# A change to a kernel

A Trainium2 kernel in raw Bass. Each change is traced through the code before it is run; then its result is given, and at the end why.

## The inputs

From the reference program:

~~~python
D_MODEL = 1024
BATCH = 1
SEQ = 256
DEPTH = 1
D_MIX = D_MODEL
LRU_WIDTH = D_MIX // 4
LRU_BLOCKS = 4
LRU_CONV = 4
LRU_C = 8.0
HG_HEADS = 4
HG_DK = 64
HG_DV = 64
HG_CHUNK = 64
ATT_HEADS = 8
ATT_HD = 64
MOBA_BLOCK = 256
MOBA_TOPK = 3
Q_BLOCK = 64
D_FF = 4 * D_MODEL
EPS = 1e-6
NEG = -1e30
TINY = 1e-30
SPLITS = (LRU_WIDTH, LRU_WIDTH,
          HG_HEADS * HG_DK, HG_HEADS * HG_DK, HG_HEADS * HG_DV, HG_HEADS * HG_DV,
          ATT_HEADS * ATT_HD, ATT_HEADS * ATT_HD, ATT_HEADS * ATT_HD)
D_IN = sum(SPLITS)
D_OUT_CAT = LRU_WIDTH + HG_HEADS * HG_DV + ATT_HEADS * ATT_HD
GLA_HEADS = 4
GLA_DK = 128
GLA_DV = 256
GLA_RANK = 16
GLA_TAU = 16.0
GLA_CHUNK = 64
GLA_QK = GLA_HEADS * GLA_DK
GLA_V = GLA_HEADS * GLA_DV
SGU_GROUPS = 8
SGU_CH = D_MODEL // SGU_GROUPS
SGU_W = SGU_GROUPS * SGU_CH
SGU_CHUNK = 128
PEER_HEADS = 8
PEER_NKEYS = 128
PEER_NEXP = PEER_NKEYS * PEER_NKEYS
PEER_DQ = 256
PEER_TOPK = 16
PEER_BLOCK = 128
IN_WIDTH = sum(IN_SIZES)
def setup_inputs(seed=0):
    out = dict(first_inputs(seed))
    for name, value in second_inputs(seed + 1).items():
        if name != "x":
            out[name + "_2"] = value
    return out
def setup_inputs(seed=0):
    import zlib
    import numpy as np
    out = dict(_drawn_inputs(seed))
    spreads = {}
    factors = {'lru_ba': 8.0,
     'lru_bx': 8.0,
     'hg_norm_w': 4.724,
     'lru_out_norm': 2.936,
     'b_ada_2': 4.011,
     'norm1_w_2': 8.0,
     'b_alpha_2': 8.0,
     'gla_norm_w_2': 8.0,
     'sgu_ln_w_2': 8.0,
     'sgu_ln_b_2': 8.0,
     'sgu_b_2': 8.0,
     'norm2_w_2': 8.0,
     'peer_w_q_2': 8.0,
     'peer_keys1_2': 8.0,
     'peer_keys2_2': 8.0,
     'peer_down_2': 8.0,
     'peer_up_2': 8.0,
     'final_norm_w_2': 2.818}
    for name, (base, spread) in spreads.items():
        noise = np.random.default_rng([zlib.crc32(name.encode()), seed]).standard_normal(out[name].shape)
        drawn = base * np.exp(spread * noise) if base else spread * noise
        out[name] = __import__('jax').numpy.asarray(drawn.astype(out[name].dtype))
    for name, factor in factors.items():
        out[name] = (out[name] * factor).astype(out[name].dtype)
    return out
~~~

## The kernel

This version passes the check below. Parts that the changes do not touch are left out, as marked.

~~~python
import concourse.bass as bass
from concourse import mybir
from concourse.alu_op_type import AluOpType as ALU
from contextlib import ExitStack
import numpy as np
F32 = mybir.dt.float32
F32R = mybir.dt.float32r
U32 = mybir.dt.uint32
BF16 = mybir.dt.bfloat16
ACT = mybir.ActivationFunctionType
AX = mybir.AxisListType
P = 128
D = 1024
T = 256
# ... lines 15 to 18 left out
NEXP_ROWS = 128
R = 4
N_IN_F, N_IN_M, N_WOUT, N_FFN, N_IN2_F, N_IN2_M, N_WOUT2, N_WQ, N_PEER = 8, 8, 8, 32, 8, 48, 8, 16, NEXP_ROWS
# ... lines 22 to 25 left out
T_FFN = T_WOUT + N_WOUT
# ... lines 27 to 30 left out
T_PEER = T_WQ + N_WQ
T_UP = T_PEER + N_PEER
T_END = T_UP + N_PEER
HALF = N_PEER // 2
# ... lines 35 to 43 left out
    before = GROUPS[:GROUPS.index(group)]
# ... lines 45 to 65 left out
    before = GROUPS[:GROUPS.index(group)]
# ... lines 67 to 107 left out
def build(nc, x, stream, ada, cols, rows, lru_w, hgmask, causal, alibi, iota, walr, wup, sguw, keys, out):
    ctx = ExitStack()
    with ctx:
# ... lines 111 to 113 left out
        def S(name):
            if name not in sems:
                sems[name] = ctx.enter_context(nc.semaphore(name))
            return sems[name]
# ... lines 118 to 123 left out
        uh = sb("uh", [P, 2, T], F32R)
        ul = sb("ul", [P, 2, T], F32R)
# ... lines 126 to 130 left out
        arena = sb("arena", [P, 32768])
# ... lines 132 to 140 left out
        def take(n, *dims):
            a = arena[:, top[0]:top[0] + n]
# ... lines 143 to 183 left out
        adar2 = arena[:, shared + 4096:shared + 8192].rearrange("p (r n) -> p r n", r=R)
# ... lines 185 to 208 left out
        eqs = arena[:, 16640:16640 + 8 * 16 * NPAIR].rearrange("p (a b) -> p a b", b=NPAIR)
# ... lines 210 to 224 left out
        units3 = arena[:, :].rearrange("p (n t) -> p n t", t=T)
        fin_t = arena[:, 2048:4096].rearrange("p (a d) -> p a d", a=TT)
        fin_g = arena[:, 4096:5120]
        fin_w = arena[:, 5120:6144]
        fin_o = arena[:, 6144:8192].rearrange("p (a d) -> p a d", a=TT)
        last_sq = arena[:, 8192:10240].rearrange("p (a d) -> p a d", a=TT)
        bank = [ctx.enter_context(nc.psum_tensor(f"bank{i}", [P, 512], F32)) for i in range(8)]
# ... lines 232 to 235 left out
        def c_(name, j=None, n=1):
            a, b = COLS[name]
            return col[:, a:b] if j is None else col[:, a + j:a + j + n]
# ... lines 239 to 250 left out
        def _(sp):
            def tile(slot, row, free):
                if free is not None:
# ... lines 254 to 268 left out
            def ada_tile(n, row=None, free=None):
                if free is None and n >= R:
                    free = n - R + 1
                if free is not None:
                    sp.wait_ge(ada_used, free)
                src = ada[n * P:(n + 1) * P, :] if row is None else ada[bass.ds(row, P), :]
                sp.dma_start((adar if n < ADA_FIRST else adar2)[:, n % R, :], src).then_inc(ada_full[n % R], 16)
# ... lines 276 to 287 left out
            first = T_FFN + 10
            with sp.Fori(0, 6) as i:
                for u in range(R):
                    for n in (first + 2 * u, first + 2 * u + 1):
# ... lines 292 to 295 left out
            for n in range(first + 48, T_IN2_F + 8):
# ... lines 297 to 306 left out
            with sp.Fori(0, (T_WOUT2 + 4 - T_IN2_F - 8) // R) as i:
# ... lines 308 to 332 left out
            with sp.Fori(0, (T_UP + HALF - T_WQ) // R - 1) as i:
                for u in range(R):
                    tile(u, i * (R * P) + (T_WQ + 8 + R + u) * P, i * R + (T_WQ + 8 + u + 1))
            sp.wait_ge(S("weighted"), 2 + N_PEER // 2)
            sp.dma_start(xs[:, :], x_spill).then_inc(S("last_in"), 16)
            sp.wait_ge(S("u_lo"), HALF)
            sp.dma_start(fin_g, g_spill).then_inc(S("last_in"), 16)
            sp.dma_start(fin_w, rows[:, 4 * D:5 * D].to_broadcast([P, D])).then_inc(S("last_in"), 16)
            with sp.Fori(0, (T_END - T_UP - HALF - 8) // R) as i:
                for u in range(R):
                    tile(u, i * (R * P) + (T_UP + HALF + 8 + u) * P, i * R + (T_UP + HALF + 8 - R + u + 1))
# ... lines 344 to 351 left out
        def _(pool):
            def lo(slot, count):
                pool.wait_ge(hi_done, count)
                nc.gpsimd.tensor_tensor(wlo[:, slot, :], raw[:, slot, :], whi[:, slot, :].bitcast(F32),
                                        ALU.subtract).then_inc(lo_done, 1)
            def los(a, b):
                with pool.Fori(0, (b - a) // R) as i:
# ... lines 359 to 363 left out
            def rs(name, tt=None):
                a = 2 * (RS_AT + SS[name])
                return st[:, a:a + 2] if tt is None else st[:, a + tt:a + tt + 1]
# ... lines 367 to 419 left out
        def _(act):
            def hi(slot, group, used):
                act.wait_ge(raw_full[slot], group * 16 + 16)
                if used is not None:
                    act.wait_ge(tile_used, used)
                nc.scalar.activation(whi[:, slot, :], raw[:, slot, :], ACT.Copy).then_inc(hi_done, 1)
            def his(a, b):
                with act.Fori(0, (b - a) // R) as i:
# ... lines 428 to 437 left out
            def sums(src, tt, n, scratch, dst, done):
                nc.scalar.activation(scratch[:, tt, 0:n], src, ACT.Square, accum_out=dst[:, tt:tt + 1])\
# ... lines 440 to 442 left out
            def upper_among(group, gains, banks):
                for b in banks:
                    act.wait_ge(acc_ready, acc_filled(group, b))
                    for j in range(2):
                        k = 2 * b + j
                        last = nc.scalar.activation(xh[:, k, :], bank[T_BANKS[b]][:, j * T:(j + 1) * T], ACT.Copy,
                                                    scale=gains[:, k:k + 1])
                    last.then_inc(S("turned_hi"), 1)
            def upper(group, gains=None, first=0, banks=range(4)):
                for b in banks:
                    act.wait_ge(acc_ready, acc_filled(group, b))
                    if gains is None:
                        last = nc.scalar.activation(xh[:, 2 * b:2 * b + 2, :],
                                                    bank[first + b][:, :].rearrange("p (a t) -> p a t", a=2), ACT.Copy)
                    else:
                        for k, src in halves(b):
                            last = nc.scalar.activation(xh[:, k, :], src, ACT.Copy, scale=gains[:, k:k + 1])
                    last.then_inc(S("turned_hi"), 1)
            def upper_shifted(group, gains, shifts, n_affine, at):
                for pair in range(2):
                    act.wait_ge(acc_ready, acc_filled(group, 2 * pair + 1))
                    for k, src in halves(2 * pair + 1, at):
                        own(nc.scalar.activation(src, src, ACT.Identity, scale=gains[:, k:k + 1], bias=shifts[:, k:k + 1]))
                    act.wait_ge(S("affine"), n_affine + pair + 1)
                    own.sync()
                    for b in (2 * pair, 2 * pair + 1):
                        nc.scalar.activation(xh[:, 2 * b:2 * b + 2, :],
                                             bank[at[b]][:, :].rearrange("p (a t) -> p a t", a=2), ACT.Copy)\
# ... lines 471 to 473 left out
            upper("mix_T", c_("mix"), banks=(0, 1))
            hi(1, 0, None)
            upper("mix_T", c_("mix"), banks=(2, 3))
# ... lines 477 to 487 left out
            nc.scalar.activation(xc, bank[1][:, :].rearrange("p (a b) -> p a b", a=2), ACT.Copy)\
# ... lines 489 to 542 left out
            def head_pT(h):
# ... lines 544 to 546 left out
                nc.scalar.activation(pT[:, h % 2, :], bank[3 if h < 6 else h - 2][:, 0:384], ACT.Copy).then_inc(S("a_pT"), 1)
            def y_upper(b):
                act.wait_ge(acc_ready, acc_filled("y_T", b))
                for j in range(2):
                    k = 2 * b + j
                    last = nc.scalar.activation(xh[:, k, :], bank[Y_BANKS[b]][:, j * T:(j + 1) * T], ACT.Copy,
# ... lines 553 to 600 left out
            def unit(slot, n):
# ... lines 602 to 605 left out
                nc.scalar.activation(uh[:, slot, :], u_, ACT.Square)
                nc.scalar.activation(u_, u_, ACT.Square).then_inc(S("ffn_act"), 1)
            def units(base, count):
                def his_of(i, n0):
                    for n in (base + 3 + n0 * 2, base + 4 + n0 * 2):
                        hi(n % R, i + n // R if i is not None else n // R,
                           i * R + (n + 1 - R) if i is not None else n + 1 - R)
# ... lines 613 to 616 left out
                with act.Fori(0, (count - 2) // 2) as j:
# ... lines 618 to 630 left out
            for tt in range(TT):
                act.wait_ge(S("in2_sq"), 2 * tt + 2)
                act.wait_ge(S("roots"), rooted(f"in2{tt}"))
                nc.scalar.activation(xn[:, tt, 512:1024], bank[2 * tt + 1][:, :], ACT.Copy, scale=rs("n1", tt))\
# ... lines 635 to 638 left out
            def read_out(group, tiles_end, dst, func, sum_to=None):
                for b in range(4):
# ... lines 641 to 644 left out
                    extra = {} if sum_to is None else dict(accum_out=sum_to[:, b:b + 1])
# ... lines 646 to 660 left out
            own.sync()
            nc.scalar.activation(t1, t1, ACT.Ln, bias=1.0).then_inc(S("z_ln"), 1)
            his(T_IN2_M + 16 + 3, T_IN2_M + 24 + 3)
            act.wait_ge(S("g_diff"), 1)
            nc.scalar.activation(t2, t1, ACT.Exp, scale=1.0 / 16)
            nc.scalar.activation(t3, t1, ACT.Exp, scale=-1.0 / 16).then_inc(S("g_dec"), 1)
            act.wait_ge(S("g_diffx"), 1)
            nc.scalar.activation(t1[:, :, 0:P], t1[:, :, 0:P], ACT.Exp, scale=-1.0 / 16)
            nc.scalar.activation(t1[:, :, P:T], tG[:, :, P:T], ACT.Exp, scale=1.0 / 16).then_inc(S("g_dec"), 1)
            his(T_IN2_M + 24 + 3, T_IN2_M + 32 + 3)
            act.wait_ge(S("r_out"), 4)
            nc.scalar.activation(xn, mr, ACT.Sigmoid).then_inc(S("r_sig"), 1)
            his(T_IN2_M + 32 + 3, T_IN2_M + 40 + 3)
            read_out("m_ga", T_IN2_M + 40, mga, ACT.Sigmoid)
            act.wait_ge(S("r_gated"), 1)
            act.wait_ge(S("gla_o"), 1)
            for tt in range(TT):
                for h in range(4):
                    nc.scalar.activation(xn[:, tt, h * T:(h + 1) * T],
                                         bank[4 + 2 * tt + h // 2][:, (h % 2) * T:(h % 2 + 1) * T], ACT.Square,
                                         accum_out=gss[:, 4 * tt + h:4 * tt + h + 1]).then_inc(S("gla_ss"), 1)
            upper_of(T_IN2_M + 40 + 3, T_WOUT2 + 2)
            for b in range(3):
                act.wait_ge(acc_ready, acc_filled("m_gb", b))
                nc.scalar.activation(bank[b][:, :], bank[b][:, :], ACT.Sigmoid).then_inc(S("gb_out"), 1)
            upper_of(T_WOUT2 + 2, T_WOUT2 + 3)
            act.wait_ge(tile_used, T_IN2_M + 48)
            nc.scalar.activation(bank[3][:, :], bank[3][:, :], ACT.Sigmoid).then_inc(S("gb_out"), 1)
            upper("merged_T", first=4)
            upper_of(T_WOUT2 + 3, T_WQ)
            upper_of(T_WQ, T_WQ + 1)
            act.wait_ge(S("x3_done"), 2)
            sums(xres[:, 0, :], 0, D, xn, s_(SS["n2"]), S("squares"))
            upper_of(T_WQ + 1, T_WQ + 2)
            for b in (2, 3):
                act.wait_ge(S("x3_done"), b + 1)
                half = slice((b % 2) * 512, (b % 2 + 1) * 512)
                nc.scalar.activation(xn[:, 1, half], xres[:, 1, half], ACT.Square, accum_out=in2_sq[:, b:b + 1])\
                    .then_inc(S("wq_sq"), 1)
            act.wait_ge(S("wq_sq"), 2)
            act.wait_ge(S("roots"), rooted("wq1"))
            nc.scalar.activation(xn[:, 1, 512:1024], xres[:, 1, 512:1024], ACT.Copy, scale=rs("n2", 1))\
                .then_inc(S("wq_right"), 1)
            act.wait_ge(S("gain_set"), 2)
            upper_shifted("wq_T", gain[:, 8:16], mod[:, 16:24], 2, range(4))
            upper_of(T_WQ + 2, T_WQ + R)
            his(T_WQ + R, T_PEER + R)
            act.wait_ge(S("spilled"), 32)
            def expert_units(c, i):
                k = i * R if i is not None else 0
                if c < HALF:
                    act.wait_ge(tile_used, k + (T_PEER + c + 1))
                else:
# ... lines 714 to 719 stand in the diff
            EXP_AT = 44
            with act.Fori(0, EXP_AT // R) as i:
                for u in range(R):
                    expert_units(u, i)
            act.wait_ge(S("top_shift"), 1)
            nc.scalar.activation(tg, tg, ACT.Exp).then_inc(S("top_exp"), 1)
            with act.Fori(0, (HALF - EXP_AT) // R) as i:
# ... lines 727 to 735 stand in the diff
                    act.wait_ge(tile_used, k + (T_UP + c + 1 - R))
                if not (c == 0 and i is None):
                    act.wait_ge(S("u_lo"), k + c)
                src = arena[:, c * T:(c + 1) * T] if i is None else arena[:, bass.ds(i * (R * T) + c * T, T)]
                nc.scalar.activation(xh[:, c % R, :], src, ACT.Copy)
                nc.scalar.activation(bank[5][:, 0:T], src, ACT.Copy).then_inc(S("u_hi"), 1)
# ... lines 742 to 750 stand in the diff
                    expert_upper(R + u, i)
            act.wait_ge(S("weighted"), 2 + N_PEER // 2)
            with act.Fori(0, HALF // R - 1) as i:
                for u in range(R):
                    expert_upper(HALF + u, i)
            for c in range(N_PEER - R, N_PEER):
                expert_upper(c, None, ahead=c + 2 < N_PEER)
            for b in range(4):
                act.wait_ge(S("x4_done"), b + 1)
                at = (b // 2, slice((b % 2) * 512, (b % 2 + 1) * 512))
                nc.scalar.activation(last_sq[:, at[0], at[1]], xres[:, at[0], at[1]], ACT.Square,
                                     accum_out=in2_sq[:, b:b + 1]).then_inc(S("last_sq"), 1)
                if b == 1:
                    act.wait_ge(S("fin_weighted"), 2)
                    act.wait_ge(S("roots"), rooted("last0"))
                    nc.scalar.activation(fin_o[:, 0, :], fin_t[:, 0, :], ACT.Copy, scale=rs("out", 0))\
                        .then_inc(S("out_first"), 1)
            act.wait_ge(S("fin_weighted"), 4)
            act.wait_ge(S("roots"), rooted("last1"))
            nc.scalar.activation(fin_o[:, 1, 512:1024], fin_t[:, 1, 512:1024], ACT.Copy, scale=rs("out", 1))\
                .then_inc(S("out_right"), 1)
        @block.tensor
        def _(pe):
            def f_tile(slot, count, dst, turned=None, ks=range(KC)):
                pe.wait_ge(lo_done, count)
                for k in ks:
                    if turned and k % 2 == 0:
                        pe.wait_ge(S("turned_lo"), turn(turned, 4, k // 2 + 1))
                    h_, l_ = whi[:, slot, k * P:(k + 1) * P], wlo[:, slot, k * P:(k + 1) * P]
                    nc.tensor.matmul(dst, h_, xh[:, k, :], start=(k == 0), stop=False)
                    nc.tensor.matmul(dst, h_, xl[:, k, :], start=False, stop=False)
                    last = nc.tensor.matmul(dst, l_, xh[:, k, :], start=False, stop=(k == KC - 1))
                if KC - 1 in ks:
                    last.then_inc(tile_used, 1)
            def first_two(base, turned, between):
                for ks in (range(KC // 2), range(KC // 2, KC)):
                    for n in (base, base + 1):
                        f_tile_wide(n % R, n + 1, bank[4 + n % 2][:, :], turned, ks)
                        if ks[0] == 0:
                            between(n - base)
            def f_tile_wide(slot, count, dst, turned=None, ks=range(KC)):
                pe.wait_ge(lo_done, count)
                for k in ks:
                    if turned and k % 2 == 0:
                        pe.wait_ge(S("turned_lo"), turn(turned, 4, k // 2 + 1))
                    h_, l_ = whi[:, slot, k * P:(k + 1) * P], wlo[:, slot, k * P:(k + 1) * P]
                    if k < KC - 1:
                        nc.tensor.matmul(dst, h_, xhl[:, :, k, :], start=(k == 0), stop=False)
                        nc.tensor.matmul(dst[:, 0:T], l_, xh[:, k, :], start=False, stop=False)
                    else:
                        nc.tensor.matmul(dst[:, 0:T], l_, xh[:, k, :], start=False, stop=False)
                        nc.tensor.matmul(dst, h_, xhl[:, :, k, :], start=False, stop=True).then_inc(tile_used, 1)
            def m_tile(slot, count, ah, al, group=None, start=False, final=False, banks=range(4),
                       used=True):
                pe.wait_ge(lo_done, count)
                start = start or group is not None
                for b in banks:
                    tt, half = b // 2, b % 2
                    cs = slice(half * 512, (half + 1) * 512)
                    ts = slice(tt * P, (tt + 1) * P)
                    if group is not None:
                        name, n = acc_freed(group, b)
                        pe.wait_ge(S(name), n)
                    nc.tensor.matmul(bank[b][:, :], ah[:, ts], whi[:, slot, cs], start=start, stop=False)
                    nc.tensor.matmul(bank[b][:, :], ah[:, ts], wlo[:, slot, cs], start=False, stop=False)
                    last = nc.tensor.matmul(bank[b][:, :], al[:, ts], whi[:, slot, cs], start=False, stop=final)
                    if used and b == banks[-1]:
                        last.then_inc(tile_used, 1)
                    elif final:
                        last.then_inc(acc_ready, 1)
            def m_group(a, group, turned=None, before=lambda k: None, within={}):
                for k in range(KC):
# ... lines 823 to 825 left out
                    def part(**kw):
                        m_tile((a + k) % R, a + k + 1, xh[:, k, :], xl[:, k, :], group if k == 0 else None,
                               final=(k == KC - 1), **kw)
                    if k in within:
                        part(banks=(0, 1), used=False)
                        within[k]()
                        part(banks=(2, 3))
                    else:
                        part()
            def m_group_by_banks(a, group, late, turned=None, before=lambda k: None, within={}, ahead=lambda b, k: None,
                                 order=range(4)):
                def tile(k, **kw):
                    m_tile((a + k) % R, a + k + 1, xh[:, k, :], xl[:, k, :], final=(k == KC - 1), **kw)
                for k in range(KC - late):
# ... lines 840 to 843 left out
                    if k in within:
                        tile(k, banks=(0, 1), used=False, **kw)
                        within[k]()
                        tile(k, banks=(2, 3), **kw)
                    else:
                        tile(k, **kw)
                for b in order:
                    for k in range(KC - late, KC):
# ... lines 852 to 854 left out
                        tile(k, banks=(b,), used=b == 3)
            def turn_of(group, src, ready, tt, bs):
                for b in bs:
# ... lines 858 to 862 left out
                    for j in range(2):
                        k = 2 * b + j
                        last = nc.tensor.transpose(bank[turn_bank(group, b)][:, j * T + tt * P:j * T + (tt + 1) * P],
                                                   src[:, tt, k * P:(k + 1) * P], ident[:, :])
                    if tt:
                        last.then_inc(acc_ready, 1)
            def transposes(group, name, src, first=0, tts=range(TT)):
                for tt in tts:
                    pe.wait_ge(S("wq_left" if tt else "wq_first"), 1)
                    for b in range(4):
# ... lines 873 to 877 left out
                        for j in range(2):
                            k = 2 * b + j
                            last = nc.tensor.transpose(bank[first + b][:, j * T + tt * P:j * T + (tt + 1) * P],
                                                       src[:, tt, k * P:(k + 1) * P], ident[:, :])
                        if tt:
                            last.then_inc(acc_ready, 1)
            def keep_warm(n, dst):
                for _ in range(n):
                    nc.tensor.matmul(dst, uh[:, 0, 0:P], uh[:, :, :].rearrange("p a t -> p (a t)"), start=True, stop=True)
# ... lines 887 to 912 left out
            def level_scores(n):
# ... lines 914 to 916 left out
                elif n < 6:
                    pe.wait_ge(S("h_acc"), 2 * n)
                elif n == 8:
# ... lines 920 to 1088 left out
            def pairs(base, count, group, name, name_of_turn):
                def m_of(slot, count_, u, ready, **kw):
                    pe.wait_ge(S(name + "_lo"), ready)
                    m_tile(slot, count_, uh[:, u, :], ul[:, u, :], **kw)
                first_two(base, name_of_turn, x1_turn)
                m_of((base + 2) % R, base + 3, 0, 1, group=group)
                with pe.Fori(0, (count - 2) // 2) as j:
# ... lines 1096 to 1194 left out
            with pe.Fori(0, N_WQ // R - 1) as i:
# ... lines 1196 to 1203 left out
                for j in range(4):
                    n = 4 * q + j
                    tt, m = n // 16, n % 16
                    last = nc.tensor.matmul(bank[q % 4][:, j * P:(j + 1) * P], pq[:, m, tt * P:(tt + 1) * P],
                                            ky[:, m % 2, :], start=True, stop=True)
                last.then_inc(S("sc_mm"), 1)
            def expert_f(c, i):
                k = i * R if i is not None else 0
                if i is not None or c >= 2:
                    pe.wait_ge(S("expert_act"), k + (c - 1))
                f_tile(c % R, k + (T_PEER + c + 1), bank[4 + c % 2][:, 0:T])
            def weights8(j, i):
                pe.wait_ge(S("onehot"), (i * 12 if i is not None else 0) + (2 * j + 2))
                pe.wait_ge(S("weighted"), (i * 6 if i is not None else 0) + max(2, j + 1))
                for t_ in range(8):
                    slot = (2 * j + t_ // 4) % 3
                    for part in range(3):
                        last = nc.tensor.matmul(bank[6 + j % 2][:, t_ * HALF:(t_ + 1) * HALF], oneB[slot][:, t_ % 4, :],
                                                oneA[:, slot, part, t_ % 4, :], start=(part == 0), stop=(part == 2))
                last.then_inc(S("weights_made"), 1)
            for c in range(R):
                expert_f(c, None)
            CHOSEN_AT = 56
            with pe.Fori(0, CHOSEN_AT // R - 1) as i:
                for u in range(R):
                    expert_f(R + u, i)
            pe.wait_ge(S("chosen"), 1)
            for j, src in enumerate((t1f, t2f, tg)):
                for tt in range(TT):
                    last = nc.tensor.transpose(bank[6 + j // 2][:, (j % 2) * T + tt * P:(j % 2) * T + (tt + 1) * P],
                                               src[:, 8 * tt:8 * tt + 8, :], ident[:, :])
            last.then_inc(S("chosen_T"), 1)
            with pe.Fori(0, (HALF - CHOSEN_AT) // R) as i:
                for u in range(R):
                    expert_f(CHOSEN_AT + u, i)
            def expert_f_wide(c, i):
                k = i * 12 if i is not None else 0
                pe.wait_ge(S("expert_act"), k + (c - 1))
                f_tile_wide(c % R, k + (T_PEER + c + 1), bank[4 + c % 2][:, :])
            for u in range(4):
                if u % 2 == 0:
                    weights8(u // 2, None)
                expert_f_wide(HALF + u, None)
            with pe.Fori(0, (HALF - 4) // 12) as i:
                for u in range(4, 16):
                    if u % 2 == 0:
                        weights8(u // 2, i)
                    expert_f_wide(HALF + u, i)
            def expert_m(c, i, per=R, **kw):
                k = i * per if i is not None else 0
                pe.wait_ge(S("u_lo"), k + (c + 1))
                m_tile(c % R, k + (T_UP + c + 1), xh[:, c % R, :], xl[:, c % R, :], **kw)
# ... lines 1256 to 1262 stand in the diff
                        weights8((HALF + c) // 2, i)
                    expert_m(c, i, per=12)
            with pe.Fori(0, HALF // R - 1) as i:
                for u in range(R):
                    expert_m(HALF + u, i)
            expert_m(N_PEER - R, None)
            for b in range(4):
                for c in range(N_PEER - R + 1, N_PEER):
                    expert_m(c, None, final=(c == N_PEER - 1), banks=(b,), used=b == 3)
        @block.vector
        def _(v):
            own = Steps(v, S("dve_steps"))
            tst, tsc, ttt, stt = nc.vector.tensor_tensor, nc.vector.tensor_scalar, nc.vector.tensor_tensor, \
                nc.vector.scalar_tensor_tensor
            def rs(name, tt):
                a = 2 * (RS_AT + SS[name]) + tt
                return st[:, a:a + 1]
            def turned(name, gains, first=0, banks=range(4), at=range(8)):
                for b in banks:
                    v.wait_ge(S("turned_hi"), turn(name, 4, b + 1))
                    if gains is None:
                        last = ttt(xl[:, 2 * b:2 * b + 2, :], bank[at[first + b]][:, :].rearrange("p (a t) -> p a t", a=2),
                                   xh[:, 2 * b:2 * b + 2, :].bitcast(F32), ALU.subtract)
                    else:
                        for j in range(2):
                            k = 2 * b + j
                            last = stt(xl[:, k, :], bank[b][:, j * T:(j + 1) * T], gains[:, k:k + 1],
                                       xh[:, k, :].bitcast(F32), ALU.mult, ALU.subtract)
                    last.then_inc(S("turned_lo"), 1)
            def turned_shifted(group, name, gains, shifts, at):
                for b in (0, 2):
                    v.wait_ge(acc_ready, acc_filled(group, b))
                    for j in range(2):
                        k = 2 * b + j
                        src = bank[at[b]][:, j * T:(j + 1) * T]
                        last = tsc(src, src, gains[:, k:k + 1], shifts[:, k:k + 1], ALU.mult, ALU.add)
                    last.then_inc(S("affine"), 1)
                turned(name, None, at=at)
            def turned_among(name, gains, banks):
                for b in banks:
                    v.wait_ge(S("turned_hi"), turn(name, 4, b + 1))
                    for j in range(2):
                        k = 2 * b + j
                        last = stt(xl[:, k, :], bank[T_BANKS[b]][:, j * T:(j + 1) * T], gains[:, k:k + 1],
                                   xh[:, k, :].bitcast(F32), ALU.mult, ALU.subtract)
                    last.then_inc(S("turned_lo"), 1)
            def ada_tile(n):
                g, m = n // 4, n % 4
                acc_ = bank[7 if n < R else 6 if n < ADA_FIRST else 4][:, :]
                w_ = (adar if n < ADA_FIRST else adar2)[:, n % R, :]
                v.wait_ge(ada_full[n % R], 16 * (n // R + 1))
                if n:
# ... lines 1315 to 1317 left out
                for j in range(2):
                    k = 2 * m + j
                    src = w_[:, j * 512:(j + 1) * 512]
                    if k == 0:
                        ins = tsc(acc_, src, sil[:, 0:1], None, ALU.mult)
                    else:
                        ins = stt(ada_sum(g) if k == KC - 1 else acc_, src, sil[:, k:k + 1], acc_, ALU.mult, ALU.add)
# ... lines 1325 to 1345 left out
            def in_f(n):
                v.wait_ge(tile_used, n + 1 if n < N_IN_F else T_IN_QK + n - N_IN_F + 1)
                k = F_ORDER[n]
                d_, src = zF[:, k, :], bank[4 + n % 2][:, 0:T]
                stt(d_, src, 0.125 if k in (8, 9, 10, 11) else 1.0, mix_r, ALU.mult, ALU.mult)\
                    .then_inc(S("in_f"), 1)
            def chunks(a, n, dst, done):
                with v.Fori(0, n // 2) as i:
                    for u in range(2):
                        v.wait_ge(tile_used, i * 2 + (a + u + 1))
                        d_ = dst[:, bass.ds(i * 2 + u, 1), :]
                        src = bank[4 + u][:, :].rearrange("p (a b t) -> p a t b", a=1, b=2)
                        nc.vector.tensor_reduce(d_, src, AX.X, ALU.add).then_inc(done, 1)
# ... lines 1359 to 1373 left out
            def totals(h):
                even_odd = lambda t_: t_.rearrange("p (a two) -> p a two", two=2)
                src, copy_ = even_odd(tot(h)), even_odd(tot_copy(h))
                for dst in (tot(2 * h), tot_copy(2 * h)):
                    own(ttt(dst.unsqueeze(2), src[:, :, 0:1], copy_[:, :, 1:2], ALU.mult))
# ... lines 1379 to 1429 left out
            def level_acc(n):
                for odd in range(2):
# ... lines 1432 to 1434 left out
                    src = bank[4 + odd][:, :].rearrange("p (a b) -> p a b", a=4)
                    dst = att[:, 4 * odd:4 * odd + 4, :]
                    mk = msk[:, min(n, 5):min(n, 5) + 1, :].bitcast(U32).to_broadcast([P, 4, P])
                    if n:
                        nc.vector.copy_predicated(dst, mk, src).then_inc(S("h_acc"), 1)
                    else:
                        ttt(dst, src, ident[:, :].unsqueeze(1).to_broadcast([P, 4, P]), ALU.mult)\
# ... lines 1442 to 1481 left out
            def a_soft(h):
# ... lines 1483 to 1485 left out
                stt(sc[:, h % 2, :], ali, -2.0 ** -(h + 1), bank[2 if h < 6 else h - 2][:, 0:384], ALU.mult, ALU.subtract)\
                    .then_inc(S("a_raw"), 1)
                v.wait_ge(S("a_raw"), h + 1)
                for tt, (a, b) in enumerate(((0, 128), (128, 384))):
                    last = nc.vector.tensor_reduce(nmx[:, 2 * h + tt:2 * h + tt + 1], sc[:, h % 2, a:b], AX.X, ALU.min)
                last.then_inc(S("a_max"), 1)
            def y_lower(b):
                v.wait_ge(S("turned_hi"), turn("y", 4, b + 1))
                for j in range(2):
                    k = 2 * b + j
                    last = stt(xl[:, k, :], bank[Y_BANKS[b]][:, j * T:(j + 1) * T], c_("ygain", k),
                               xh[:, k, :].bitcast(F32), ALU.mult, ALU.subtract)
# ... lines 1498 to 1514 left out
            nc.vector.tensor_reduce(hss, h2.rearrange("p a (h e) -> p (a h) e", h=4), AX.X, ALU.add)\
# ... lines 1516 to 1575 left out
            for i in range(N_FFN):
# ... lines 1577 to 1582 left out
                nc.vector.tensor_reduce(u_, bank[4 + i % 2][:, :].rearrange("p (a t) -> p t a", a=2), AX.X, ALU.add)\
                    .then_inc(S("ffn_sum"), 1)
                v.wait_ge(S("ffn_act"), i + 1)
                ttt(ul[:, i % 2, :], u_, uh[:, i % 2, :].bitcast(F32), ALU.subtract).then_inc(S("ffn_lo"), 1)
# ... lines 1587 to 1629 left out
            def in2_f(n):
                v.wait_ge(tile_used, T_IN2_F + n + 1)
                nc.vector.tensor_reduce(qk[:, n, :], bank[2 + n % 2][:, :].rearrange("p (a t) -> p t a", a=2), AX.X,
# ... lines 1633 to 1676 left out
            own(stt(t2, t2, 0.0, t1, ALU.min, ALU.subtract))
# ... lines 1678 to 1686 left out
            ttt(v8(t1), v8(tG), v8(tG)[:, :, 63:64].to_broadcast([P, 8, P]), ALU.subtract).then_inc(S("g_diff"), 1)
            read_out("m_v", T_IN2_M + 24, mv, "v_out")
            v.wait_ge(S("g_dec"), 1)
            ttt(t1[:, :, 0:P], tG[:, :, 0:P], tG[:, :, P - 1:P].to_broadcast([P, 4, P]), ALU.subtract)\
# ... lines 1691 to 1733 left out
            turned("merged", None, first=4, banks=(0, 1))
# ... lines 1735 to 1738 left out
            turned("merged", None, first=4, banks=(2, 3))
# ... lines 1740 to 1793 left out
            ttt(tg, tv, tv[:, :, 0:1].to_broadcast([P, 16, 16]), ALU.subtract).then_inc(S("top_shift"), 1)
# ... lines 1795 to 1798 left out
            for tt in range(TT):
# ... lines 1800 to 1810 left out
                        own(ttt(e4[:, l + j // 2, ks], hits[j],
                                cidx[:, 8 * tt + l + j // 2, :].unsqueeze(1).to_broadcast([P, 8, NPAIR]), ALU.mult))
                    own.sync()
                own(nc.vector.tensor_reduce(tid[:, ls, :].rearrange("p a b -> p (a b)"), eqs, AX.X, ALU.add))
                own.sync()
            own(nc.vector.tensor_copy(tiu.bitcast(U32), tid)); own.sync()
            own(tsc(tp.bitcast(U32), tiu.bitcast(U32), 7, None, ALU.logical_shift_right))
            own(tsc(tiu.bitcast(U32), tiu.bitcast(U32), 127, None, ALU.bitwise_and)); own.sync()
            own(nc.vector.tensor_copy(t1f, tp.bitcast(U32)))
            own(nc.vector.tensor_copy(t2f, tiu.bitcast(U32)))
            v.wait_ge(S("top_exp"), 1)
            own(nc.vector.tensor_reduce(tsm, tg, AX.X, ALU.add)); own.sync()
            own(nc.vector.reciprocal(trs, tsm)); own.sync()
            ttt(tg, tg, trs.unsqueeze(2).to_broadcast([P, 16, 16]), ALU.mult).then_inc(S("chosen"), 1)
            v.wait_ge(S("chosen_T"), 1)
            own(nc.vector.tensor_copy(picks[:, 2, :], bank[7][:, 0:T])); own.sync()
            own(ttt(rest, bank[7][:, 0:T], picks[:, 2, :], ALU.subtract)); own.sync()
            own(nc.vector.tensor_copy(picks[:, 3, :], rest)); own.sync()
            own(ttt(picks[:, 4, :], rest, picks[:, 3, :], ALU.subtract)); own.sync()
            for j in range(2):
                nc.vector.tensor_copy(picks[:, j, :], bank[6][:, j * T:(j + 1) * T]).then_inc(S("weighted"), 1)
            v.wait_ge(S("weighted"), 2)
            def iota_into(b, src):
                own(nc.vector.tensor_copy(bank[b][:, 0:P], src)); own.sync()
            def tokens(n, q, i):
                return slice(n * q, n * q + n) if i is None else bass.ds(i * 48 + n * q, n)
            def onehots(half, q, i):
                g = HALF * half + q
                k = (0 if i is None else i * 12) + g
                if g >= 3:
                    v.wait_ge(S("weights_made"), (0 if i is None else i * 6) + ((g - 3) // 2 + 1))
                ts, slot = tokens(4, q, i), g % 3
                if g:
                    v.wait_ge(S("onehot"), k)
                bc = lambda s_, n: picks[:, s_, ts].unsqueeze(2).to_broadcast([P, 4, n])
                own_bank = bank[4 if half and q >= 3 else 0]
                counts = own_bank[:, 0:P].unsqueeze(1)
                same = own_bank[:, P:P + 4 * HALF].rearrange("p (t n) -> p t n", t=4)
                ttt(same, bc(0, HALF), counts[:, :, HALF * half:HALF * (half + 1)].to_broadcast([P, 4, HALF]),
                    ALU.is_equal).then_inc(S("same"), 1)
                ttt(oneB[slot], bc(1, P), counts.to_broadcast([P, 4, P]), ALU.is_equal)
                v.wait_ge(S("same"), k + 1)
                ttt(oneA[:, slot], same.unsqueeze(1).to_broadcast([P, 3, 4, HALF]),
                    picks[:, 2:5, ts].unsqueeze(3).to_broadcast([P, 3, 4, HALF]), ALU.mult).then_inc(S("onehot"), 1)
            def weigh(half, j, i):
                n = HALF // 2 * half + j
                v.wait_ge(S("weights_made"), (0 if i is None else i * 6) + (n + 1))
                dst = units3[:, HALF * half:HALF * (half + 1), tokens(8, j, i)]
                ttt(dst, dst, bank[6 + n % 2][:, :].rearrange("p (t n) -> p n t", t=8), ALU.mult)\
                    .then_inc(S("weighted"), 1)
            def lower(c, i, per=R):
                k = 0 if i is None else i * per
# ... lines 1863 to 1875 stand in the diff
                elif half == 0:
                    onehots(1, q - HALF, i)
            def down_pair(j, i):
                onehots_next(0, 2 * j + 3, i)
                weigh(0, j, i)
# ... lines 1881 to 1886 stand in the diff
                if 2 * j + 2 < HALF:
                    lower(2 * j + 2, i, per=12)
                weigh(1, j, i)
                onehots_next(1, 2 * j + 4, i)
                if 2 * j + 2 < HALF:
                    lower(2 * j + 3, i, per=12)
            iota_into(0, iot)
            for q in range(3):
                onehots(0, q, None)
# ... lines 1896 to 1906 stand in the diff
                    for j in range(2, 8):
                        pair(j, i)
                for j in range(26, 32):
                    pair(j, None)
            with v.Fori(0, HALF // R) as i:
                for u in range(R):
                    lower(HALF + u, i)
            v.wait_ge(S("last_in"), 48)
            for b in range(4):
                filled("peer", b, T_END)
                tt, cs = b // 2, slice((b % 2) * 512, (b % 2 + 1) * 512)
                own(ttt(bank[b][:, :], bank[b][:, :], fin_g[:, cs], ALU.mult)); own.sync()
                ttt(xres[:, tt, cs], xres[:, tt, cs], bank[b][:, :], ALU.add).then_inc(S("x4_done"), 1)
                v.wait_ge(S("x4_done"), b + 1)
                ttt(fin_t[:, tt, cs], xres[:, tt, cs], fin_w[:, cs], ALU.mult).then_inc(S("fin_weighted"), 1)
            v.wait_ge(S("fin_weighted"), 4)
            v.wait_ge(S("roots"), rooted("last1"))
            tsc(fin_o[:, 1, 0:512], fin_t[:, 1, 0:512], rs("out", 1), None, ALU.mult).then_inc(S("out_left"), 1)
def f_tiles(w):
    n = w.shape[1] // P
    return w.reshape(KC, P, n, P).transpose(2, 1, 0, 3).reshape(n, P, D)
def columns(v_):
    return v_.reshape(-1, P).T
def interleave(f, m):
    order = [f[0]]
    for i in range(len(f) - 1):
        order += [f[i + 1], m[i]]
    return order + [m[len(m) - 1]]
def kernel(**inputs):
    import concourse.bacc as bacc
    from concourse.bass_utils import run_bass_kernel_spmd
    a = {k: np.asarray(v_) for k, v_ in inputs.items()}
    w_in, w_in2 = a["w_in"][0], a["w_in_2"][0]
    at = np.cumsum([0, 512, 512, 1024, 1024, 16, 1024, 1024, 1024, 1024])
    q2, k2, v2, r2, alr, su, sv, ga, gb = (w_in2[:, at[j]:at[j + 1]] for j in range(9))
    in_f = list(f_tiles(np.concatenate([w_in[:, 0:1024], w_in[:, 1536:2560]], 1))[F_ORDER])
    tiles = in_f[:N_IN_F]
    tiles += list(np.concatenate([w_in[:, 1024:1536], w_in[:, 2560:3072]], 1).reshape(KC, P, D))
    tiles += in_f[N_IN_F:]
    tiles += list(a["w_out"][0].reshape(KC, P, D))
    tiles += interleave(f_tiles(a["w_ff1"][0]), a["w_ff2"][0].reshape(N_FFN, P, D))
    tiles += list(f_tiles(np.concatenate([q2, k2], 1)))
    for w in (sv, su, v2, r2, ga, gb):
        tiles += list(w.reshape(KC, P, D))
    tiles += list(a["w_out_2"][0].reshape(KC, P, D))
    tiles += list(f_tiles(a["peer_w_q_2"][0]))
    down = a["peer_down_2"][0].reshape(N_PEER, P, KC, P).transpose(0, 3, 2, 1).reshape(N_PEER, P, D)
    tiles += list(down) + list(a["peer_up_2"][0].reshape(N_PEER, P, D))
    hg = a["hg_norm_w"][0]
    b_ada = a["b_ada_2"][0].reshape(6, D)
    w_ada = a["w_ada_2"][0].reshape(4, 2, P, 6, 2, 512)[:, :, :, [0, 1, 3, 4, 2, 5]]
    w_ada = w_ada.transpose(3, 4, 0, 2, 1, 5).reshape(N_ADA * P, D)
# ... lines 1959 to 1998 left out
~~~

## The check

Each version is built for the chip and then run in the instruction-level simulator with its race detector on. The run must end, and the outputs must be finite and agree with the reference within bounds. A version can fail by a data race, a semaphore race, a deadlock, NaN or inf, wrong values, a read of memory that it has not written, or a refusal by the build. The simulator fills memory that was never written with NaN and refuses most reads of bytes that still belong to an earlier tile. The race detector takes semaphore waits and drains, with what follows from them, as order. Queue order serves between TensorE's matmuls and transposes, except in the row-tile case below; on another engine it does not order a compute instruction's write after an earlier compute instruction's read, whatever the distance. It also counts as data races, when nothing orders them, two engines on one PSUM bank and 32-partition quadrant, reads included; two matmuls from different row tiles of one tiling mode into one bank and quadrant; and two Pool instructions in which different Q7 cores both read or both write the same 16 partitions, the cores being counted from each operand's start partition. A wait on an engine's compute instruction covers its earlier compute instructions. Most reads of SBUF or PSUM bytes last written under another tensor's name are refused, padding included.

## Change 1, to the kernel above

~~~diff
--- before.py
+++ after.py
@@ -714,6 +714,8 @@
                     act.wait_ge(S("expert_sum"), k + (c - HALF + 1))
                 dst = arena[:, c * T:(c + 1) * T] if i is None else arena[:, bass.ds(i * (R * T) + c * T, T)]
                 src = bank[(4 if c < HALF else 1) + c % 2][:, 0:T]
+                if c == N_PEER - 1:
+                    src = bank[4][:, P:P + T]
                 nc.scalar.activation(dst, src, ACT.Gelu).then_inc(S("expert_act"), 1)
                 n = T_PEER + c + R
                 hi(n % R, (i + n // R) if i is not None else n // R, k + (n + 1 - R))
@@ -727,9 +729,21 @@
                 for u in range(R):
                     expert_units(EXP_AT + u, i)
             act.wait_ge(S("weighted"), 2)
-            with act.Fori(0, HALF // R) as i:
+            with act.Fori(0, HALF // R - 1) as i:
                 for u in range(R):
                     expert_units(HALF + u, i)
+            def first_upper(c):
+                src = arena[:, c * T:(c + 1) * T]
+                nc.scalar.activation(uh[:, c, :], src, ACT.Copy)
+                nc.scalar.activation(bank[3][:, c * T:(c + 1) * T], src, ACT.Copy).then_inc(S("u_hi"), 1)
+            for c in range(N_PEER - R, N_PEER - 2):
+                expert_units(c, None)
+            act.wait_ge(S("weighted"), 2 + HALF // 2)
+            first_upper(0)
+            expert_units(N_PEER - 2, None)
+            act.wait_ge(S("u_lo"), 1)
+            first_upper(1)
+            expert_units(N_PEER - 1, None)
             def expert_upper(c, i, ahead=True):
                 k = i * R if i is not None else 0
                 if not (c < R and i is None):
@@ -742,9 +756,8 @@
                 n = T_UP + c + 2
                 if ahead and n >= T_UP + R:
                     hi(n % R, (i + n // R) if i is not None else n // R, k + (n + 1 - R))
-            act.wait_ge(S("weighted"), 2 + HALF // 2)
             act.wait_ge(S("expert_act"), N_PEER)
-            for c in range(R):
+            for c in range(2, R):
                 expert_upper(c, None)
             with act.Fori(0, HALF // R - 1) as i:
                 for u in range(R):
@@ -1256,7 +1269,19 @@
             for c in range(4):
                 if c % 2 == 0:
                     weights8((HALF + c) // 2, None)
-                expert_m(c, None, start=(c == 0))
+                if c == 0:
+                    first = (0, T_UP + 1, uh[:, 0, :], ul[:, 0, :])
+                    pe.wait_ge(S("u_lo"), 1)
+                    pe.wait_ge(S("expert_act"), N_PEER - 1)
+                    m_tile(*first, start=True, banks=(1, 2), used=False)
+                    pe.wait_ge(S("counts_moved"), 1)
+                    m_tile(*first, start=True, banks=(0,), used=False)
+                    pe.wait_ge(S("u_lo"), 2)
+                    m_tile(*first, start=True, banks=(3,))
+                elif c == 1:
+                    m_tile(1, T_UP + 2, uh[:, 1, :], ul[:, 1, :])
+                else:
+                    expert_m(c, None)
             with pe.Fori(0, (HALF - 4) // 12) as i:
                 for c in range(4, 16):
                     if c % 2 == 0:
@@ -1863,13 +1888,20 @@
                 v.wait_ge(S("u_hi"), k + (c + 1))
                 ttt(xl[:, c % R, :], bank[5][:, 0:T], xh[:, c % R, :].bitcast(F32), ALU.subtract)\
                     .then_inc(S("u_lo"), 1)
+            def first_lower(c):
+                v.wait_ge(S("u_hi"), c + 1)
+                ttt(ul[:, c, :], bank[3][:, c * T:(c + 1) * T], uh[:, c, :].bitcast(F32), ALU.subtract)\
+                    .then_inc(S("u_lo"), 1)
             def summed(c, i):
                 k = 0 if i is None else i * 12
                 v.wait_ge(tile_used, k + (T_PEER + HALF + c + 1))
                 if c >= 2:
                     v.wait_ge(S("expert_act"), k + (HALF + c - 1))
                 both_ = bank[4 + c % 2][:, :].rearrange("p (a t) -> p t a", a=2)
-                nc.vector.tensor_reduce(bank[1 + c % 2][:, 0:T], both_, AX.X, ALU.add).then_inc(S("expert_sum"), 1)
+                dst = bank[1 + c % 2][:, 0:T]
+                if c == HALF - 1 and i is None:
+                    dst = bank[4][:, P:P + T]
+                nc.vector.tensor_reduce(dst, both_, AX.X, ALU.add).then_inc(S("expert_sum"), 1)
             def onehots_next(half, q, i):
                 if q < HALF:
                     onehots(half, q, i)
@@ -1881,6 +1913,11 @@
                 summed(2 * j, i)
                 if j < HALF // 2 - 1:
                     onehots_next(0, 2 * j + 4, i)
+                else:
+                    first_lower(0)
+                    onehots(1, 2, None)
+                    nc.vector.tensor_copy(bank[4][:, 0:P], bank[0][:, 0:P]).then_inc(S("counts_moved"), 1)
+                    v.wait_ge(S("counts_moved"), 1)
                 summed(2 * j + 1, i)
             def up_pair(j, i):
                 onehots_next(1, 2 * j + 3, i)
@@ -1896,11 +1933,8 @@
             v.wait_ge(S("expert_act"), HALF)
             for half, pair in ((0, down_pair), (1, up_pair)):
                 if half:
-                    onehots(1, 2, None)
+                    first_lower(1)
                     v.wait_ge(S("expert_act"), N_PEER)
-                    iota_into(4, bank[0][:, 0:P])
-                    lower(0, None)
-                    lower(1, None)
                 for j in range(2):
                     pair(j, None)
                 with v.Fori(0, 4) as i:
~~~

### Trace

1. Hunks in order.
- ACT `expert_units`: for c = 127 the Gelu source becomes bank 4, columns 128 to 383.
- ACT loop: `Fori` is cut to 15 trips. Units 124 to 127 are unrolled, with `first_upper(0)` and `first_upper(1)` between them (arena to `uh`, bank 3, `u_hi`).
- ACT: the `weighted` wait moves up, and `expert_upper` starts at c = 2.
- PE: up tiles 0 and 1 read `uh`/`ul`. Tile 0 goes in bank order (1,2), 0, 3 with new waits.
- DVE: `first_lower` is new (bank 3, `uh` to `ul`, `u_lo`), and `summed(63)` writes bank 4.
- DVE `down_pair(31)`: adds `first_lower(0)`, `onehots(1, 2)` and a copy from bank 0 to bank 4 with `counts_moved`.
- DVE start of the second half: `first_lower(1)` replaces `onehots(1, 2)`, `iota_into(4, ...)`, `lower(0)` and `lower(1)`.

2. ACT loop ranges. With HALF = 64 and R = 4, 15 trips cover c = 64..123, then 124, 125, 126 and 127 follow with i None. The test `c == N_PEER - 1` cannot fire inside a loop, whose c is at most 67. Unit c waits `expert_sum` at c-63: 61, 62, 63, 64. Its `hi` handles tile T_PEER+c+4 and waits for `tile_used` T_PEER+c+1. The sequence is the old one.

3. Could the early part of the chain deadlock?
- Unit 124 needs `summed(60)` and unit 125 needs `summed(61)`, both in `down_pair(30)`.
- ACT then waits `weighted` 34. Two picks copies plus `weigh(0, 0..31)` give 34, the last in `down_pair(31)`, before its additions. That needs `weights_made` 32, so `weights8(31)`.
- PE issues `weights8(31)` before `expert_f_wide(126)`, after tile 125, which needs `expert_act` 124.
- None of these needs ACT to be past unit 125.

4. The rest of the chain.
- DVE `summed(62)` needs `tile_used` T_PEER+127 and `expert_act` 125. Tile 126 waits `expert_act` 125, unit 124. Available.
- `first_lower(0)` waits `u_hi` 1, from `first_upper(0)` after unit 125 and `weighted` 34. Available.
- `onehots(1, 2)` has g = 66: `weights_made` 63//2+1 = 32 and `onehot` 66 (g = 0..65, with g = 65 issued at the start of this pair). Available.
- `summed(63)` needs tile 127 (PE waits `expert_act` 126, unit 125) and `expert_act` 64+62 = 126. Available.
- ACT unit 126 needs `expert_sum` 63; `first_upper(1)` needs `u_lo` 1; unit 127 needs `expert_sum` 64. No cycle.

5. Does the copy into `bank[4][:, 0:P]` race with `summed(62)` reading all of bank 4 on DVE? Queue order does not cover a write after a read. `first_lower(0)`'s `u_hi` wait says nothing about `summed(62)`, and `onehot` 66 names an instruction issued before it. Inside `onehots(1, 2)`, however, `v.wait_ge(S("same"), k + 1)` waits for 67, incremented by this call's comparison, issued after `summed(62)`. A wait on it covers the earlier reduce. The copy and `summed(63)` both come after that wait. PE's write of bank 4 by tile 126 was already ordered by `tile_used`.

6. `summed(63)` reads bank 5 and writes columns 128..383 of bank 4, 256 floats, inside the 512. The copied counts at 0..127 are untouched. ACT reads the result after `expert_sum` 64. Could DVE overwrite it? The next DVE writer of those columns is `same` in `onehots(1, 3)`, which follows `v.wait_ge(S("expert_act"), N_PEER)`. That wait also keeps the two engines apart on bank 4. The counts are read there after `v.wait_ge(S("counts_moved"), 1)`, so the read after write is closed too.

7. Bank 3.
- `first_upper(0)` writes columns 0..255, and DVE reads them after `u_hi` 1.
- `first_upper(1)` writes 256..511 only after `act.wait_ge(S("u_lo"), 1)`, so ACT and DVE never meet in the bank.
- DVE reads again after `u_hi` 2. PE starts bank 3 after `u_lo` 2.
- Earlier score matmuls into `bank[q % 4]` and their readers precede the DVE work that `weighted` 34 covers.

8. Banks 1, 2 and 0 on PE.
- Bank 1 is last read by unit 126, and PE waits `expert_act` 127, which is exactly that unit.
- Bank 2 is last written by `summed(61)` and read by unit 125; `summed(63)` no longer touches it.
- Bank 0 is last used by `onehots(1, 2)` and the copy. `counts_moved` is the copy's own increment and covers the earlier DVE reads of `same`. Later half-1 calls have q = 3 or more and select bank 4.

9. PE accumulation. Each of the four banks gets `start=True` on its first matmul for tile 0, and nothing else starts a group there. The Trainium skill's PSUM page says `first_mm` clears the bank's bits and overwrites, so the old values in banks 0 to 3 do not enter the sums. Only the bank 3 part keeps `used=True`, the last in PE order, so `tile_used` rises once, to T_UP+1, after all reads of slot 0. Tile 1 increments once as well.

10. `uh`/`ul` readiness and reuse. PE's `u_lo` 1 implies `u_hi` 1 and both halves of unit 0; `u_lo` 2 covers tile 1. Old readers of `uh` are the FFN and `keep_warm` on PE, whose later `tile_used` increments ACT has waited for, and DVE, covered by `weighted`. The same holds for `ul` on DVE. Shapes are [P,256] F32R, as `xh`/`xl` had. Any alias of these buffers would stand in omitted lines; printed lines show none. The arena columns of units 0 and 1 are final at `weighted` 34.

11. Is `xh` overwritten while the down tiles read it? `expert_upper(2)` waits `expert_act` 128, which needs `expert_sum` 64 and so `tile_used` T_PEER+128. Its bank 5 write also follows `summed(63)` through that chain. It waits `u_lo` 2, matching two `first_lower` increments. `lower(2)` waits `u_hi` 3: two from `first_upper` and one here.

12. Start of the up half on DVE.
- `onehots(1, 3)`, g = 67, needs `weights_made` 33 from `weights8(32)`, which PE issues before tile 0 with `onehot` 66 and `weighted` 33, both met.
- PE `weights8(33)` needs `onehot` 68, g = 66 and 67. PE reaches it after tiles 0 and 1, whose waits are `lo_done`, `u_lo` 2, `expert_act` 127 and `counts_moved`, none dependent on `weights8(33)`.
- `expert_upper(2)`'s `hi` for T_UP+4 waits `tile_used` T_UP+1, given by PE's tile 0. `expert_upper(3)` waits `u_lo` 3, from `lower(2)`. No cycle.

13. Operand rules. The new DVE copy has one PSUM input. `first_lower` has one PSUM and one SBUF input. The reduce has one PSUM input and fp32 output. ACT writes fp32 to bank 3. All legal. `counts_moved`, `u_hi` and `u_lo` each have one incrementing engine, so no wait can be met by a stray increment.

14. Weighing. No printed line yields a fault. The riskiest access is the counts copy into bank 4 behind `summed(62)`'s read, closed by the `same` wait inside `onehots(1, 2)`. Next is PE's early start on banks 1 and 2, closed by `expert_act` 127. The remaining doubt is omitted aliases of `uh`/`ul`. The forecast is a pass.

Verdict before the run: it passes the check (chance of passing: 86 in 100).

### Result

The version passed the check.

## Why change 1 passed

A near version failed with a data race:

~~~text
PsumBankConflict: PSUM bank conflict (core 0): Activation WRITE(bank3) and the earlier DVE READ(bank3) both use PSUM bank 3, partitions 0-31, and nothing orders them: the earlier instruction is DVE instruction #1145 and engine Activation is only synchronized with DVE instructions through #1144.
Prior Instruction I-8238 : DVE TensorTensor wait:S[u_hi]>=1 out=[dt.float32r@ul_set:[[512, 128], [1, 256]]] in=[dt.float32@bank3_set:[[512, 128], [1, 256]], dt.float32@uh_set:[[512, 128], [1, 256]]] op=AluOpType.subtract  update:S[u_lo]++1
[cut]
~~~

From that version to this one:

~~~diff
--- before.py
+++ after.py
@@ -714,5 +714,7 @@
                     act.wait_ge(S("expert_sum"), k + (c - HALF + 1))
                 dst = arena[:, c * T:(c + 1) * T] if i is None else arena[:, bass.ds(i * (R * T) + c * T, T)]
-                src = bank[5 if c == N_PEER - 1 else (4 if c < HALF else 1) + c % 2][:, 0:T]
+                src = bank[(4 if c < HALF else 1) + c % 2][:, 0:T]
+                if c == N_PEER - 1:
+                    src = bank[4][:, P:P + T]
                 nc.scalar.activation(dst, src, ACT.Gelu).then_inc(S("expert_act"), 1)
                 n = T_PEER + c + R
@@ -740,4 +742,5 @@
             first_upper(0)
             expert_units(N_PEER - 2, None)
+            act.wait_ge(S("u_lo"), 1)
             first_upper(1)
             expert_units(N_PEER - 1, None)
@@ -1896,5 +1899,7 @@
                     v.wait_ge(S("expert_act"), k + (HALF + c - 1))
                 both_ = bank[4 + c % 2][:, :].rearrange("p (a t) -> p t a", a=2)
-                dst = bank[5 if c == HALF - 1 and i is None else 1 + c % 2][:, 0:T]
+                dst = bank[1 + c % 2][:, 0:T]
+                if c == HALF - 1 and i is None:
+                    dst = bank[4][:, P:P + T]
                 nc.vector.tensor_reduce(dst, both_, AX.X, ALU.add).then_inc(S("expert_sum"), 1)
             def onehots_next(half, q, i):
~~~

The passing version depends most on `act.wait_ge(S("u_lo"), 1)` before `first_upper(1)`. `first_lower(0)` on DVE reads `bank[3]` columns 0 to 255, and `first_upper(1)` on Activation writes columns 256 to 511 of the same bank. Disjoint columns do not help. The PSUM page of the Trainium skill says two engines on one bank and quadrant collide whatever the columns, and the check counts it too.

Unit 126 does not order the two. It waits `expert_sum` 63, the increment of `summed(62)`, which is issued just before `first_lower(0)`. The near version shows this gap: its message has the DVE read as #1145 and Activation synchronized only through #1144. The DVE instruction is `first_lower(0)`: `u_hi` >= 1, a bank 3 input, `ul` out, `u_lo` incremented. The message names only an Activation write of bank 3; that it is the write in `first_upper(1)` follows from the code. The added wait takes that very `u_lo` increment, so the read has ended.

The other accesses close as well. The counts copy follows the `same` 67 wait after `summed(62)`. PE enters banks 1 and 2 after `expert_act` 127 and bank 0 after `counts_moved`. It enters bank 3 after `u_lo` 2. A run of the near version on a chip is not run.

The trace in hindsight. The forecast was right. Step 7 decided it, with `act.wait_ge(S("u_lo"), 1)` keeping Activation and DVE apart on bank 3; step 14 ranked other accesses as riskier. The counts were recomputed: `onehots(1, 2)` has g = 66 and needs `weights_made` 32, `same` reaches 67, and `summed(63)` waits `expert_act` 126. Step 7's older score readers and step 10's older readers and aliases of `uh` and `ul` rested on left-out lines. The pass settles those doubts for the check.

To carry over. When a change gives two engines halves of one PSUM bank in turn, check that the second write waits on the increment of the very read before it or of a later compute instruction of that engine, since a count from the instruction just ahead of that read falls one short.
